# A change to a kernel

A Trainium2 kernel in Tile. Each change is traced through the code before it is run; then its result is given, and at the end why.

## The inputs

From the reference program:

~~~python
D_MODEL = 1024
BATCH = 1
SEQ = 512
DEPTH = 1
CHUNK = 64
POOL_WINDOWS = (2, 4, 8, 16)
N_POOL_GROUPS = len(POOL_WINDOWS)
POOL_WIDTH = D_MODEL // 2
POOL_GROUP_DIM = POOL_WIDTH // N_POOL_GROUPS
SSM_HEAD_DIM = 64
SSM_WIDTH = 3 * D_MODEL // 2
SSM_HEADS = SSM_WIDTH // SSM_HEAD_DIM
SSM_GROUPS = 4
SSM_STATE = 128
CONV_WIDTH = 4
MIX_WIDTH = POOL_WIDTH + SSM_WIDTH
CONV_CHANNELS = SSM_WIDTH + 2 * SSM_GROUPS * SSM_STATE
IN_PROJ_WIDTH = POOL_WIDTH + SSM_WIDTH + CONV_CHANNELS + SSM_HEADS
D_FF = 2816
FFN_RES_WEIGHT = 0.5
N_SUBLAYERS = 3
NORM_EPS = 1e-5
kernel_name = "hybrid_pool_ssd_macaron_adaln_block"
_first_inputs = setup_inputs
~~~

The reference program's inputs, by name, type and shape:

~~~text
x: float32 [1, 512, 1024]
c: float32 [1, 1024]
w_ada: float32 [1, 1024, 9216]
b_ada: float32 [1, 9216]
norm_g: float32 [1, 3, 1024]
ffn1_in: float32 [1, 1024, 5632]
ffn1_out: float32 [1, 2816, 1024]
w_in: float32 [1, 1024, 4632]
w_pool: float32 [1, 4, 128, 128]
pool_scale: float32 [1, 512]
conv_w: float32 [1, 4, 2560]
conv_b: float32 [1, 2560]
dt_bias: float32 [1, 24]
a_log: float32 [1, 24]
d_skip: float32 [1, 24]
ssm_norm_g: float32 [1, 1536]
w_out: float32 [1, 2048, 1024]
ffn2_in: float32 [1, 1024, 5632]
ffn2_out: float32 [1, 2816, 1024]
final_g: float32 [1024]
~~~

## The kernel

This version passes the check below. Parts that the changes do not touch are left out, as marked.

~~~python
from contextlib import ExitStack
import numpy as np
import concourse.bass as bass
import concourse.tile as tile
from concourse import mybir
F32 = mybir.dt.float32
F32R = mybir.dt.float32r
I32 = mybir.dt.int32
AF = mybir.ActivationFunctionType
ALU = mybir.AluOpType
PSUM = bass.MemoryType.PSUM
P = 128
NT = 512
HT = 256
KD = 8
NPAIR = 22
PORTIONS = ((0, 8), (8, 16), (16, 22))
NHEAD = 24
NG = 4
NCHK = 4
EPS = 1e-5
NSTART = 3
LATE1 = 2
LATE2 = 2
# ... lines 25 to 37 stand in the diff
WARM3 = 2
BOOST = 2
SUMS_IN = 1
TURN = 7
FILL_IN = 6
SPREAD_IN = 4
LAST_KS = (10, 11, 12, 3, 2, 1, 0, 13, 14, 15)
ORDER = 'd0 B0 C0 x0 x1 x2 B1 z4 C1 x3 z5 x4 x5 B2 z6 C2 x6 z7 x7 x8 z8 z9 B3 C3 x9 z10 x10 x11 z11 p3 p2 p1 p0'
# ... lines 46 to 52 left out
FULL = (0, NT)
HALF_A, HALF_B = (0, HT), (HT, NT)
# ... lines 55 to 69 left out
K_CNT = 256
K_SEL = 282
NCONST = K_SEL + NHEAD
class Weights:
    def __init__(self, nc, pool, units, big):
        self.nc, self.pool, self.units, self.big = nc, pool, units, big
        self.raw, self.split = [], []
# ... lines 77 to 92 stand in the diff
            i = len(self.split)
            _, count, width, extra = self.units[i]
# ... lines 95 to 104 stand in the diff
                    lo = self.pool.tile([P, KD * P], F32R, name="w_lo", tag="w_lo", bufs=RING)
                r = raw[:, c:c + n]
                nc.scalar.copy(out=hi[:, :n], in_=r)
                if between:
                    between()
# ... lines 110 to 115 stand in the diff
        used = max(u for u in range(len(self.units) + 1) if self.first[u] <= self.done)
# ... lines 117 to 123 stand in the diff
                self.done = self.at
            self.unit += 1
            self.ensure(self.unit + 1)
            self.fill()
        part = self.split[self.unit][self.at - self.first[self.unit]]
        self.at += 1
        return part
    def take(self, n, hold=False):
        return [self.next(hold) for _ in range(n)]
    def release(self, n, fill=True):
        self.done += n
        if fill:
            self.fill()
class Norm:
# ... lines 138 to 143 stand in the diff
        with self.blk.tc.high_priority():
            self.root = self.blk.roots(self.blk.accs[sl], sl, KD * P)
    def stats(self, sl):
        self.rs[sl] = self.blk.spread(self.root)
# ... lines 148 to 154 stand in the diff
        self.blk.nc.scalar.activation(out=xs, in_=xs, func=AF.Copy, scale=self.blk.vec[:, C_FG + k:C_FG + k + 1])
    def finish(self):
        blk, nc = self.blk, self.blk.nc
        chunks = range(HALF_B[0] // P, HALF_B[1] // P)
        n = len(chunks)
        banks = [[blk.bank() for _ in range(2)] for _ in chunks]
        todo = [(k, j) for k in range(KD) for j in range(n)]
        def turn(count):
            for k, j in todo[:count]:
                c = chunks[j]
                o = k % 4 * P
                nc.tensor.transpose(out=banks[j][k // 4][:, o:o + P], in_=blk.x[:, k, c * P:(c + 1) * P],
                                    identity=blk.ident)
            del todo[:count]
        turn(TURN)
        ps = blk.bank()
        for i, acc in enumerate(blk.accs[HALF_B]):
            blk.token_sums(ps, i * n, [acc], chunks)
        turn(len(todo))
        v, y, t, u = blk.root_tiles(n)
        count = KD * P
        V = nc.vector
        V.tensor_scalar(out=v, in0=ps[:, 0:n], scalar1=1.0 / count, scalar2=EPS, op0=ALU.mult, op1=ALU.add)
        V.scalar_tensor_tensor(out=v, in0=ps[:, n:2 * n], scalar=1.0 / count, in1=v, op0=ALU.mult, op1=ALU.add)
        blk.inv_root(v, y, t, u)
        stores = []
        for j, i in ((0, 0), (0, 1), (1, 0), (1, 1)):
            o = blk.big()
# ... lines 183 to 186 left out
            stores.append((blk.a["out1"][j * P:(j + 1) * P, i * NT:(i + 1) * NT], o))
        for dst, o in stores:
            nc.sync.dma_start(out=dst, in_=o)
    def apply(self, sl, k):
        blk = self.blk
        o = blk.x[:, k, slice(*sl)]
        blk.nc.vector.scalar_tensor_tensor(out=o, in0=o, scalar=blk.vec[:, C_FG + k:C_FG + k + 1], in1=self.rs[sl],
                                           op0=ALU.mult, op1=ALU.mult)
        blk.nc.sync.dma_start(out=blk.a["out0"][:, k, :], in_=o)
class Block:
    def __init__(self, ctx, tc, a):
        self.tc, self.nc, self.a = tc, tc.nc, a
        self.sb = ctx.enter_context(tc.tile_pool(name="sb", bufs=1))
        self.ps = ctx.enter_context(tc.tile_pool(name="ps", bufs=1, space=PSUM))
        self.W = Weights(self.nc, self.sb, self.plan(), self.big)
    def big(self, dt=F32):
        return self.sb.tile([P, NT], dt, name="big", tag="big", bufs=NBIG)
    def tmp(self, dt=F32):
        return self.sb.tile([P, NT], dt, name="tmp", tag="tmp", bufs=NTMP)
    def sq(self):
        return self.sb.tile([P, NT], F32, name="sq", tag="sq", bufs=NSQ)
    def bank(self, tag="mm"):
        return self.ps.tile([P, NT], F32, name="ps_" + tag, tag="all", bufs=8)
    def new_act(self):
        return self.big(F32R), self.big(F32R)
    def new_h(self):
        return [self.new_act() for _ in range(KD)]
    def plan(self):
        a = self.a
        u = [(a["w1s"][k], 2 * NSTART, P, False) for k in range(KD)]
        def stream(ap):
            n = ap.shape[1] // P
            for t in range(0, n, KD):
# ... lines 220 to 228 stand in the diff
        ffn(1, NSTART)
        halves(a["w_inH"])
        for kind, i in self.mixer_order():
            if kind == "in":
                u.append((a["w_in"][i], KD, P, False))
            elif kind != "dt" and i == 0:
                stream(a["w_out" + kind[3:]])
        halves(a["ffn2_inH"])
        ffn(2, 2)
        return u
    @staticmethod
    def mixer_order():
        def tile(name):
            kind, i = name[0], int(name[1:])
# ... lines 243 to 262 stand in the diff
        self.nc.scalar.copy(out=hi[:, s], in_=src[:, :n])
        eng = self.nc.gpsimd if pool else self.nc.vector
        eng.tensor_tensor(out=lo[:, s], in0=src[:, :n], in1=hi[:, s].bitcast(F32), op=ALU.subtract)
    def accumulate(self, acc, q):
        self.nc.gpsimd.tensor_tensor(out=acc, in0=acc, in1=q, op=ALU.add)
    def inv_root(self, v, y, t, u):
        V = self.nc.vector
        V.tensor_scalar(out=y.bitcast(I32), in0=v.bitcast(I32), scalar1=-0.5, scalar2=float(0x5F3759DF),
                        op0=ALU.mult, op1=ALU.add)
        V.tensor_tensor(out=t, in0=y, in1=y, op=ALU.mult)
        V.tensor_tensor(out=t, in0=t, in1=v, op=ALU.mult)
        V.tensor_scalar(out=u, in0=t, scalar1=0.375, scalar2=-1.25, op0=ALU.mult, op1=ALU.add)
        V.tensor_tensor(out=u, in0=u, in1=t, op=ALU.mult)
        V.scalar_tensor_tensor(out=y, in0=u, scalar=1.875, in1=y, op0=ALU.add, op1=ALU.mult)
        V.tensor_tensor(out=t, in0=y, in1=y, op=ALU.mult)
        V.scalar_tensor_tensor(out=t, in0=t, scalar=-0.5, in1=v, op0=ALU.mult, op1=ALU.mult)
        V.scalar_tensor_tensor(out=y, in0=t, scalar=1.5, in1=y, op0=ALU.add, op1=ALU.mult)
# ... lines 280 to 284 left out
    def root_tiles(self, n):
        return [self.sb.tile([P, NCHK], F32, name="root", tag="root", bufs=8)[:, :n] for _ in range(4)]
    def roots(self, accs, sl, count):
        chunks = range(sl[0] // P, sl[1] // P)
        ps = self.bank()
# ... lines 290 to 292 left out
        self.nc.vector.tensor_scalar(out=v, in0=ps[:, 0:n], scalar1=1.0 / count, scalar2=EPS,
                                     op0=ALU.mult, op1=ALU.add)
        self.inv_root(v, y, t, u)
        return y
    def spread(self, y):
        n = y.shape[1]
        ps = self.bank()
# ... lines 300 to 303 left out
    def square_into(self, src, sl, acc, first):
        s = slice(*sl)
        if first:
            self.nc.scalar.activation(out=acc[:, s], in_=src, func=AF.Square)
            return
        q = self.sq()[:, :sl[1] - sl[0]]
        self.nc.scalar.activation(out=q, in_=src, func=AF.Square)
        self.accumulate(acc[:, s], q)
    def ada_load(self, k):
        ws = []
        for q in range(4):
            w = self.big()
            self.nc.sync.dma_start(out=w, in_=self.a["ada0"][k, q])
            ws.append(w)
        self.W.load(k + 1)
        return ws
    def ada_first(self, ws):
        nc = self.nc
        pa = self.bank()
        for d in range(KD):
            o = 32 * (d % 4)
            nc.tensor.matmul(pa[o:o + 32, 0:HT], lhsT=self.sc32[:, d, :],
                             rhs=ws[d // 2][:, (d % 2) * HT:(d % 2 + 1) * HT], start=d < 4, stop=d >= 4)
        row = self.tmp()
        nc.scalar.copy(out=row[:, :HT], in_=pa[:, :HT])
        return row
    def ada_turn(self, k, row):
        nc = self.nc
        pt = self.bank()
# ... lines 333 to 336 left out
        nc.vector.tensor_reduce(out=m, in_=pt[:, :HT].rearrange("p (j q r) -> p j q r", j=2, r=32)[:, :, :, 0],
                                axis=mybir.AxisListType.X, op=ALU.add)
        nc.vector.scalar_tensor_tensor(out=self.gs[:, 0, k:k + 1], in0=self.mod[:, 1, k:k + 1],
                                       scalar=self.ng[:, 0, k:k + 1], in1=self.gb[:, k:k + 1],
                                       op0=ALU.mult, op1=ALU.add)
        nc.vector.tensor_tensor(out=m[:, 0:1], in0=m[:, 0:1], in1=self.bada[:, 0, k:k + 1], op=ALU.add)
    def ada_rest(self):
        nc, V = self.nc, self.nc.vector
        steps = [(j, h, q) for j in (2, 4, 3, 5, 7, 6, 8) for h in range(2) for q in range(KD)]
        ws = {}
        def load(i):
            if i < len(steps):
                j, h, q = steps[i]
                ws[i] = self.big()
                nc.sync.dma_start(out=ws[i], in_=self.a["ada"][j - 2, h, q])
        def finish(j):
            m = self.mod[:, j, :]
            V.tensor_tensor(out=m, in0=m, in1=self.bada[:, j, :], op=ALU.add)
            sub, typ = divmod(j, 3)
            if typ == 1:
                V.scalar_tensor_tensor(out=self.gs[:, sub, :], in0=m, scalar=1.0, in1=self.ng[:, sub, :],
                                       op0=ALU.add, op1=ALU.mult)
            elif typ == 2 and sub != 1:
                V.tensor_scalar(out=m, in0=m, scalar1=0.5, scalar2=None, op0=ALU.mult)
        for i in range(PREADA):
            load(i)
        acc = turn = late = None
        for i, (j, h, q) in enumerate(steps):
            load(i + PREADA)
            if late and self.pumps > late[1]:
                finish(late[0])
                late = None
            if turn and self.pumps > turn[1]:
                self.ada_row(*turn[0])
                if turn[0][1] == 1:
                    late = turn[0][0], self.pumps
                turn = None
            if q == 0:
                acc = self.big()
                V.tensor_scalar(out=acc, in0=ws.pop(i), scalar1=self.sc[:, q:q + 1], scalar2=None, op0=ALU.mult)
            else:
                V.scalar_tensor_tensor(out=acc, in0=ws.pop(i), scalar=self.sc[:, q:q + 1], in1=acc,
                                       op0=ALU.mult, op1=ALU.add)
            if q == KD - 1:
                turn = (j, h, acc), self.pumps
            yield
        while self.pumps == turn[1]:
            yield
        self.ada_row(*turn[0])
        at = self.pumps
        if late:
            finish(late[0])
        while self.pumps == at:
            yield
        finish(turn[0][0])
    def ada_row(self, j, h, acc):
        nc = self.nc
        ps = self.bank("y")
# ... lines 395 to 397 left out
        row = self.tmp()
        nc.scalar.copy(out=row[:, 0:P], in_=ps[:, 0:P])
        for i in range(4):
            o = 64 * h + 16 * i
            nc.sync.dma_start(out=self.mod[o:o + 16, j, :],
                                in_=row[32 * i:32 * i + 1, 0:P].rearrange("o (p k) -> o p k", k=KD))
    def pump(self, n):
# ... lines 405 to 422 stand in the diff
            nc.vector.scalar_tensor_tensor(out=lo[:, s], in0=t, scalar=shift, in1=hi[:, s].bitcast(F32),
                                           op0=ALU.add, op1=ALU.subtract)
    def add_out(self, ps, m, sl, gate, stats):
        n = sl[1] - sl[0]
        xs = self.x[:, m, sl[0]:sl[1]]
        self.nc.vector.scalar_tensor_tensor(out=xs, in0=ps[:, :n], scalar=self.mod[:, gate, m:m + 1], in1=xs,
                                            op0=ALU.mult, op1=ALU.add)
        if stats == "last":
# ... lines 431 to 433 left out
        elif stats:
            self.square_into(xs, sl, self.sacc, m == 0)
    def out_full(self, m, acts, gate, stats, mid=None):
        ps = self.bank()
        self.product(ps, None, acts, mid=mid)
        return lambda: self.add_out(ps, m, FULL, gate, stats)
    def out_halves(self, ms, acts, gate, norm, spread):
        nk, n = len(acts), len(ms)
        self.accs = {}
        ws = []
        todo = list(range(KD))
        def stats(time):
            if time >= spread and HALF_A not in norm.rs:
                norm.stats(HALF_A)
        for sl in (HALF_A, HALF_B):
            prev = None
            for i, m in enumerate(ms):
                ps = self.bank()
                if sl == HALF_A:
                    ws.append(self.W.take(nk, hold=True))
                self.product(ps, ws[i], acts, sl, mid=(lambda f: stats(i + f)) if sl == HALF_B else None)
                if prev:
                    self.add_out(*prev, sl, gate, True)
                    if sl == HALF_B:
                        norm.scale(prev[1])
                prev = ps, m
                if sl == HALF_A:
                    self.W.fill(BOOST)
                    continue
                self.W.release(nk, False)
                if i == 0:
                    norm.sums(HALF_A)
                stats(i + 1)
                if HALF_A in norm.rs:
                    for k in todo[:-(-len(todo) // (n - i))]:
                        norm.apply(HALF_A, todo.pop(0))
            with self.tc.high_priority():
                self.add_out(*prev, sl, gate, "last")
# ... lines 472 to 478 stand in the diff
                if sl == HALF_A:
                    self.W.auto = False
                    ws += self.W.take(n, hold=True)
                    self.W.auto = True
                if sl == HALF_A and k == FILL_IN:
                    self.W.fill()
                for i in range(n):
                    self.mm3(pss[i], ws[n * k + i], norm.h[k], sl, k == 0, k == KD - 1)
                if sl == HALF_B and k % 2:
                    self.W.release(2 * n)
                if sl == HALF_A and k == SUMS_IN:
                    norm.sums(HALF_B)
                if sl == HALF_A and k == SPREAD_IN:
                    norm.stats(HALF_B)
# ... lines 493 to 498 stand in the diff
        sa = self.tmp()[:, :n]
        nc.scalar.activation(out=sa, in_=pa[:, :n], func=AF.Silu)
# ... lines 501 to 518 stand in the diff
            for m in range(late if last else KD):
                self.out_full(m, acts, gate, last)()
                self.pump(pumps[1])
            if last:
                self.pump(1000)
                norm = norm()
                for m in range(late):
                    norm.scale(m)
                self.out_halves(range(late, KD), acts, gate, norm, spread)
    def start(self):
        E = mybir.EngineType
        with self.tc.manual_schedule(engines={E.PE, E.Activation, E.DVE, E.Pool, E.SP}):
            return self.first_pairs()
    def first_pairs(self):
        nc, sb, a = self.nc, self.sb, self.a
        V, S = nc.vector, nc.scalar
        vec = sb.tile([P, NVEC], F32, name="vec")
        cst = sb.tile([P, NCONST], F32, name="cst")
        self.wpool = sb.tile([P, NT], F32, name="wpool")
        self.x = sb.tile([P, KD, NT], F32, name="x")
# ... lines 539 to 553 left out
        self.gs = sb.tile([P, 3, KD], F32, name="gs")
        self.sacc = sb.tile([P, NT], F32, name="sacc")
        t = self.tmp()
        S.activation(out=t[:, 0:1], in_=ones[:, 0:1], func=AF.Silu)
        bank = self.bank()
        def warm(n):
            for _ in range(n):
                nc.tensor.matmul(bank[:, 0:P], lhsT=ones, rhs=ones, start=True, stop=True)
        warm(WARM)
        accs = [self.sacc, self.big()]
        self.gb = sb.tile([P, KD], F32, name="gb")
        psum = self.bank()
        for k in range(KD):
            acc = accs[k % 2 or k == 6]
            if k < 2:
                S.activation(out=acc, in_=self.x[:, k, :], func=AF.Square)
            else:
                q = self.tmp()
                S.activation(out=q, in_=self.x[:, k, :], func=AF.Square)
                V.tensor_tensor(out=acc, in0=acc, in1=q, op=ALU.add)
# ... lines 574 to 576 left out
        S.activation(out=self.sc32, in_=vec[:, C_C:C_C + KD].broadcast_to([P, KD, 32]), func=AF.Silu)
        S.activation(out=self.sc, in_=vec[:, C_C:C_C + KD], func=AF.Silu)
        V.scalar_tensor_tensor(out=self.gb, in0=self.bada[:, 1, :], scalar=1.0, in1=self.ng[:, 0, :],
                               op0=ALU.add, op1=ALU.mult)
        self.token_sums(psum, NCHK, [(accs[1], 0)], range(NCHK))
        v, y, t, u = self.root_tiles(NCHK)
        V.tensor_scalar(out=v, in0=psum[:, 0:NCHK], scalar1=1.0 / (KD * P), scalar2=EPS, op0=ALU.mult, op1=ALU.add)
        V.scalar_tensor_tensor(out=v, in0=psum[:, NCHK:2 * NCHK], scalar=1.0 / (KD * P), in1=v,
                               op0=ALU.mult, op1=ALU.add)
        self.inv_root(v, y, t, u)
        loads, rows = {}, {}
        h = self.new_h()
        def load(k):
            if k < KD:
                loads[k] = self.ada_load(k)
            else:
# ... lines 593 to 601 stand in the diff
        first(0)
        rs = self.spread(y)
        warm(WARM3)
        n0 = self.tmp()
        def between():
            self.ada_turn(0, rows[0])
            V.tensor_tensor(out=n0, in0=self.x[:, 0, :], in1=rs, op=ALU.mult)
        self.W.ensure(1, between)
        gs, shift = self.gs[:, 0, 0:1], self.mod[:, 0, 0:1]
        hi, lo = h[0]
        S.activation(out=hi, in_=n0, func=AF.Identity, scale=gs, bias=shift)
        V.scalar_tensor_tensor(out=n0, in0=n0, scalar=gs, in1=hi.bitcast(F32), op0=ALU.mult, op1=ALU.subtract)
        V.tensor_scalar(out=lo, in0=n0, scalar1=shift, scalar2=None, op0=ALU.add)
        pss = [self.bank() for _ in range(2 * NSTART)]
        T = nc.tensor
        for k in range(KD):
            load(k + 3)
            ws = self.W.take(2 * NSTART)
            for i, ps in enumerate(pss):
                if k == 0:
                    T.matmul(ps, lhsT=ws[i][0], rhs=h[0][0], start=True, stop=False)
                    T.matmul(ps, lhsT=ws[i][1], rhs=h[0][0], start=False, stop=False)
                else:
                    self.mm3(ps, ws[i], h[k], FULL, False, k == KD - 1)
                if i == 0 and k == 0:
                    first(1)
                if i == (3 if k == 0 else 1) and k < KD - 1:
                    self.W.ensure(k + 2)
                    prepare(k + 1)
                if k == 0 and i == 2 * NSTART - 1:
                    for w, p in zip(ws, pss):
                        T.matmul(p, lhsT=w[0], rhs=h[0][1], start=False, stop=False)
                if i == 2 * NSTART - 1 and k < KD - 2:
# ... lines 635 to 640 stand in the diff
            self.glu(pss[2 * j], pss[2 * j + 1], FULL, gs[j])
        self.bg, self.pumps = self.ada_rest(), 0
        nc.sync.dma_start(out=cst, in_=a["cst"])
# ... lines 644 to 650 stand in the diff
        u, s = self.big(), self.tmp()
        nc.scalar.mul(out=s, in_=ps, mul=1.0 / win)
        nc.scalar.copy(out=u, in_=ps)
        step = 1
        while step < win:
            d = self.tmp()
            G.tensor_tensor(out=d[:, step:], in0=s[:, step:], in1=s[:, :NT - step], op=ALU.add)
            G.tensor_copy(out=d[:, :step], in_=s[:, :step])
            s, step = d, 2 * step
        e = win - 1
        G.tensor_tensor(out=s[:, :e], in0=s[:, :e], in1=self.cst[:, K_CNT + e - 1 - i:K_CNT + 2 * e - 1 - i], op=ALU.mult)
        G.tensor_tensor(out=u, in0=s, in1=u, op=ALU.subtract)
        return u
    def pool_out(self, i, d, act):
        nc = self.nc
        ps = self.bank("t")
        nc.tensor.matmul(ps, lhsT=self.wpool[:, i * P:(i + 1) * P], rhs=d, start=True, stop=True)
        m = self.tmp()
        nc.scalar.activation(out=m, in_=ps, func=AF.Identity, scale=self.vec[:, C_PS + i:C_PS + i + 1])
        self.split(m, *act)
    def dt_all(self, ps):
        nc, V, S, T = self.nc, self.nc.vector, self.nc.scalar, self.nc.tensor
        sb = self.sb
        raw = self.tmp()
        S.copy(out=raw, in_=ps)
        yield
        pt = self.bank()
        NC = NCHK * NHEAD
        for c in range(NCHK):
            T.matmul(pt[:, c * NHEAD:(c + 1) * NHEAD], lhsT=raw[:, c * P:(c + 1) * P],
# ... lines 681 to 688 left out
        both = sb.tile([P, NCHK + 1, NHEAD], F32, name="both")
        e, ea = both[:, :NCHK], both[:, NCHK]
        V.tensor_copy(out=ea, in_=self.vec[:, C_AL:C_AL + NHEAD])
        V.tensor_tensor(out=xb, in0=pt[:, :NC].rearrange("p (c h) -> p c h", h=NHEAD),
                        in1=rep(self.vec[:, C_DTB:C_DTB + NHEAD]), op=ALU.add)
        V.scalar_tensor_tensor(out=e, in0=xb, scalar=-1.0, in1=xb, op0=ALU.mult, op1=ALU.min)
        S.activation(out=both, in_=both, func=AF.Exp)
        yield
        V.tensor_scalar(out=r, in0=e, scalar1=2.0, scalar2=None, op0=ALU.add)
        V.reciprocal(out=r, in_=r)
        V.tensor_tensor(out=s, in0=e, in1=r, op=ALU.mult)
        V.tensor_tensor(out=s2, in0=s, in1=s, op=ALU.mult)
        V.tensor_scalar(out=p, in0=s2, scalar1=1.0 / 15, scalar2=None, op0=ALU.mult)
        for n in (13, 11, 9, 7, 5, 3):
            V.scalar_tensor_tensor(out=p, in0=p, scalar=1.0 / n, in1=s2, op0=ALU.add, op1=ALU.mult)
        V.scalar_tensor_tensor(out=p, in0=p, scalar=1.0, in1=s, op0=ALU.add, op1=ALU.mult)
        V.tensor_scalar(out=xb, in0=xb, scalar1=0.0, scalar2=None, op0=ALU.max)
        self.dt = col("dt")
        V.scalar_tensor_tensor(out=self.dt, in0=p, scalar=2.0, in1=xb, op0=ALU.mult, op1=ALU.add)
        a2 = self.big().rearrange("p (c h) -> p c h", h=P)
# ... lines 709 to 713 left out
        pc = self.bank("t")
        T.matmul(pc[:, 0:NC], lhsT=self.tri, rhs=a2[:, :, 0:NHEAD], start=True, stop=True)
        pe = self.bank("t")
        T.matmul(pe[:, 0:NC], lhsT=self.ones, rhs=a2[:, :, 0:NHEAD], start=True, stop=True)
        pr = self.bank("t")
        for c in range(NCHK):
            T.matmul(pr[:, c * P:(c + 1) * P], lhsT=a2[:, c, :], rhs=self.tri, start=True, stop=True)
        self.ncs = col("ncs")
        S.mul(out=flat(self.ncs), in_=pc[:, 0:NC], mul=-1.0)
        self.dst = col("dst")
        V.tensor_tensor(out=flat(self.dst), in0=pe[:, 0:NC], in1=flat(self.ncs), op=ALU.add)
        S.activation(out=self.dst, in_=self.dst, func=AF.Exp)
        self.dec = col("dec")
        S.activation(out=flat(self.dec), in_=pe[:, 0:NC], func=AF.Exp)
        self.csr = sb.tile([P, NT], F32R, name="csr")
        S.copy(out=self.csr, in_=pr)
        V.tensor_tensor(out=self.csr[32:56, :], in0=pr[32:56, :], in1=self.csr[32:56, :].bitcast(F32),
                        op=ALU.subtract)
        self.sel = sb.tile([P, NHEAD], F32R, name="sel")
        S.copy(out=self.sel, in_=self.cst[:, K_SEL:K_SEL + NHEAD])
        self.maskr = sb.tile([P, P], F32R, name="maskr")
        S.copy(out=self.maskr, in_=self.cst[:, K_MASK:K_MASK + P])
        self.idr = sb.tile([P, P], F32R, name="idr")
        self.tc.keep_in_program_order(S.copy(out=self.idr, in_=self.ident))
    def conv(self, i, ps):
        V, S = self.nc.vector, self.nc.scalar
        acc = self.big()
        def tap(j):
            return self.cwh[:, 4 * i + j:4 * i + j + 1]
        S.activation(out=acc, in_=ps, func=AF.Identity, scale=tap(3), bias=self.cwh[:, 80 + i:81 + i])
        for s in range(1, 4):
            V.scalar_tensor_tensor(out=acc[:, s:], in0=ps[:, :NT - s], scalar=tap(3 - s), in1=acc[:, s:],
                                   op0=ALU.mult, op1=ALU.add)
        t = self.tmp()
        S.activation(out=t, in_=acc, func=AF.Tanh)
        V.scalar_tensor_tensor(out=acc, in0=t, scalar=1.0, in1=acc, op0=ALU.add, op1=ALU.mult)
# ... lines 750 to 764 left out
    def head(self, g):
        S, T, c_ = self.nc.scalar, self.nc.tensor, self.c_
# ... lines 767 to 771 left out
        S.copy(out=btok, in_=pt)
# ... lines 773 to 776 left out
        S.copy(out=sc, in_=pt)
        self.grp[g] = {"btok": btok, "sc": sc, "ct": ct, "y": []}
    def one(self, p):
        V, S, T, G, c_, v4 = self.nc.vector, self.nc.scalar, self.nc.tensor, self.nc.gpsimd, self.c_, self.v4
# ... lines 781 to 800 left out
        V.tensor_tensor(out=v4(xd), in0=v4(pt), in1=heads(self.dt), op=ALU.mult)
        xe = st["xe"] = self.tmp()
        V.tensor_tensor(out=v4(xe[:, :3 * P]), in0=v4(xd[:, :3 * P]), in1=heads(self.dst, 0, 3), op=ALU.mult)
        for e in st["e"]:
            V.tensor_tensor(out=e, in0=e, in1=sc, op=ALU.mult)
        selp = st["selp"] = self.sb.tile([P, 2, 64], F32R, name="selp", tag="selp", bufs=2)
        G.tensor_copy(out=selp, in_=self.cst[:, K_SEL + h0:K_SEL + h0 + 2].broadcast_to([P, 2, 64]))
    def two(self, p):
        V, S, T, c_, v4 = self.nc.vector, self.nc.scalar, self.nc.tensor, self.c_, self.v4
# ... lines 810 to 823 left out
        S.copy(out=s[:, c_(0)], in_=pst[:, c_(0)])
        ec = st["ec"] = self.tmp()
        S.activation(out=ec[:, :3 * P], in_=pe[:, :3 * P], func=AF.Exp)
        for c in (1, 2):
            V.tensor_tensor(out=v4(s[:, c_(c)]), in0=v4(s[:, c_(c - 1)]), in1=heads(self.dec, c, c + 1), op=ALU.mult)
            V.tensor_tensor(out=s[:, c_(c)], in0=s[:, c_(c)], in1=pst[:, c_(c)], op=ALU.add)
        V.scalar_tensor_tensor(out=xs, in0=xs, scalar=self.vec[:, C_DS + p:C_DS + p + 1], in1=yd,
                               op0=ALU.mult, op1=ALU.add)
    def three(self, p):
        V, S, T, G, c_ = self.nc.vector, self.nc.scalar, self.nc.tensor, self.nc.gpsimd, self.c_
        st, gr = self.pair_st.pop(p), self.grp[p // 3]
        y, ec = st["xs"], st["ec"]
        yo = self.bank("y")
        for c in range(3):
            T.matmul(yo[:, c_(c)], lhsT=st["s"][:, c_(c)], rhs=gr["ct"][:, c_(c + 1)], start=True, stop=True)
        V.tensor_tensor(out=ec[:, :3 * P], in0=ec[:, :3 * P], in1=yo[:, :3 * P], op=ALU.mult)
        self.accumulate(y[:, P:], ec[:, :3 * P])
        G.tensor_tensor(out=y, in0=y, in1=self.z.pop(p), op=ALU.mult)
        gr["y"].append(y)
    def squares(self, p):
        gr = self.grp[p // 3]
        if p % 3 == 0:
            gr["acc"] = self.big()
        self.square_into(gr["y"][p % 3], FULL, gr["acc"], p % 3 == 0)
    def group_sums(self, g):
        gr = self.grp[g]
        gr["root"] = self.roots([(gr["acc"], 0)], FULL, 4 * 3 * P)
    def group_norm(self, g):
        gr = self.grp.pop(g)
        rs = self.spread(gr["root"])
        for i, y in enumerate(gr["y"]):
            q = 3 * g + i
            self.nc.vector.scalar_tensor_tensor(out=y, in0=y, scalar=self.sgh[:, q:q + 1], in1=rs,
                                                op0=ALU.mult, op1=ALU.mult)
            self.acts[4 + q] = self.new_act()
            self.split(y, *self.acts[4 + q])
    def mixer(self, norm, after):
        V = self.nc.vector
        self.z, self.convd, self.grp, self.pair_st = {}, {}, {}, {}
        acts = self.acts = {}
        h = norm.h
# ... lines 865 to 872 left out
        self.in_halves(4, norm, z_halves)
        plan = []
        def at(time, f, *args):
            plan.append((time, f, args))
            plan.sort(key=lambda e: e[0])
        def until(time):
            while plan and plan[0][0] <= time:
                _, f, args = plan.pop(0)
                f(*args)
        for p, s in enumerate(STARTS):
# ... lines 883 to 885 left out
            for d, f in zip(STAGES, (self.one, self.two, self.three, self.squares)):
# ... lines 887 to 890 left out
        def pool(i, ps):
            d = self.pool_mix(i, ps)
            def later():
                acts[i] = self.new_act()
                self.pool_out(i, d, acts[i])
# ... lines 896 to 898 left out
        for n, (kind, i) in enumerate(order):
            until(n)
            if kind in ("dt", "in"):
                ps = self.bank()
                if kind == "dt":
                    for part in range(2):
                        for k in range(KD):
                            o = 32 * (k % 4)
                            self.nc.tensor.matmul(ps[o:o + 32, :], lhsT=self.wdt[:, k * 32:(k + 1) * 32],
                                                  rhs=h[k][part].bitcast(F32), start=part == 0 and k < 4,
                                                  stop=part == 1 and k >= 4)
# ... lines 910 to 913 left out
                self.product(ps, None, h, mid=lambda f: until(n + f))
                if i < 4:
                    at(n + EVAC, pool, i, ps)
                elif i < 16:
                    at(n + EVAC, self.silu_z, i - 4, ps, FULL)
                else:
                    at(n + EVAC, conv, i - 16, ps)
            else:
                ks = range(4, 10) if kind == "outA" else LAST_KS
                at(n + 1, self.out_full(i, [acts[k] for k in ks], 5, kind == "outB", lambda f: until(n + f)))
        until(len(order))
# ... lines 925 to 944 stand in the diff
    m, l = np.arange(P)[:, None], np.arange(P)[None, :]
    c[:, K_TRI:K_TRI + P] = m <= l
    c[:, K_MASK:K_MASK + P] = np.where(m <= l, 0.0, -1e30)
    at = K_CNT
    for win in (2, 4, 8, 16):
        c[:, at:at + win - 1] = win / np.arange(1, win, dtype=np.float32)
        at += win - 1
# ... lines 952 to 954 left out
def arrange(inputs):
    v = {n: np.asarray(a) for n, a in inputs.items()}
    a = {}
    a["x"] = v["x"][0].T.reshape(KD, P, NT).transpose(1, 0, 2)
    def cols(t):
        return t.reshape(-1, P).T
# ... lines 961 to 966 left out
    assert a["vec"].shape == (P, NVEC)
    a["cst"] = constants()
    wa = v["w_ada"][0].reshape(KD, P, 9, KD, P)
    a["ada0"] = wa[:, :, 0:2].transpose(3, 1, 0, 2, 4).reshape(KD, P, 4, NT).transpose(0, 2, 1, 3)
    a["ada"] = wa[:, :, 2:].transpose(2, 0, 1, 4, 3).reshape(7, KD, P, 2, NT).transpose(0, 3, 1, 2, 4)
# ... lines 972 to 977 left out
    a["w1s"] = a["ffn1_in"][:2 * NSTART].reshape(2 * NSTART, P, KD, P).transpose(2, 1, 0, 3).reshape(KD, P, -1)
    a["ffn2_in"] = w_in(v["ffn2_in"])
    for f in (1, 2):
        for i, (p0, p1) in enumerate(PORTIONS):
            a["ffn%d_out%d" % (f, i)] = w_out(v["ffn%d_out" % f], range(p0, p1))
# ... lines 983 to 987 left out
    a["ffn2_inH"] = a["ffn2_in"][0:4].reshape(4, P, 4, 2, P).transpose(2, 1, 3, 0, 4).reshape(4, P, KD * P)
    a["w_dt"] = np.zeros((P, KD, 32), np.float32)
    a["w_dt"][:, :, :NHEAD] = wi[:, 36 * P:].reshape(KD, P, NHEAD).transpose(1, 0, 2)
    a["w_dt"] = a["w_dt"].reshape(P, -1)
    a["w_pool"] = v["w_pool"][0].transpose(1, 0, 2).reshape(P, NT)
    return {n: np.ascontiguousarray(t) for n, t in a.items()}
# ... lines 994 to 1000 stand in the diff
        aps[name] = nc.dram_tensor("in_%s_dram" % name, t.shape, mybir.dt.from_np(t.dtype), kind="ExternalInput").ap()
    aps["out0"] = nc.dram_tensor("out_0_dram", (P, KD, HT), F32, kind="ExternalOutput").ap()
    aps["out1"] = nc.dram_tensor("out_1_dram", (HT, KD * P), F32, kind="ExternalOutput").ap()
    with tile.TileContext(nc) as tc, tc.manual_schedule(engines={mybir.EngineType.PE}), ExitStack() as ctx:
        Block(ctx, tc, aps).run()
    r = run_bass_kernel_spmd(nc, [arrays], core_ids=[0])
    first, second = (r.results[0]["out_%d_dram" % i] for i in range(2))
    return np.concatenate([first.transpose(1, 0, 2).reshape(KD * P, HT).T, second])[None]
~~~

## The check

Each version is built for the chip and then run in the instruction-level simulator with its race detector on. The run must end, and the outputs must be finite and agree with the reference within bounds. A version can fail by a data race, a semaphore race, a deadlock, NaN or inf, wrong values, a read of memory that it has not written, or a refusal by the build. The simulator fills memory that was never written with NaN and refuses most reads of bytes that still belong to an earlier tile. Tile gives a tile its slot at its first write; tiles of one tag take their slots in the order in which the code first writes them, while other ready work may be reordered; a deadlock over slots is found when the kernel is built. The race detector takes semaphore waits and drains, with what follows from them, as order. Queue order serves between TensorE's matmuls and transposes, except in the row-tile case below; on another engine it does not order a compute instruction's write after an earlier compute instruction's read, whatever the distance. It also counts as data races, when nothing orders them, two engines on one PSUM bank and 32-partition quadrant, reads included; two matmuls from different row tiles of one tiling mode into one bank and quadrant; and two Pool instructions in which different Q7 cores both read or both write the same 16 partitions, the cores being counted from each operand's start partition. A wait on an engine's compute instruction covers its earlier compute instructions. Most reads of SBUF or PSUM bytes last written under another tensor's name are refused, padding included.

## Change 1, to the kernel above

~~~diff
--- before.py
+++ after.py
@@ -25,13 +25,15 @@
 MLATE = 5
 SPREAD1, SPREAD2, SPREAD3 = 3.6, 1.8, 2.4
 RING = 5
-RAW = 3
+RAW = 4
+NSUM = 2
+LOADS = 5
 AHEAD = 3
 NBIG = 50
 NSQ = 2
 NTMP = 8
 PREADA = 5
-PUMPS = (6, 1)
+PUMPS = (4, 3)
 WARM = 22
 WARM1 = 0
 WARM2 = 3
@@ -77,16 +79,40 @@
         self.first, self.ring = [0], [0]
         for _, count, _, extra in units:
             self.first.append(self.first[-1] + count)
-            self.ring.append(self.ring[-1] + (not extra))
+            self.ring.append(self.ring[-1] + (extra is not True))
         self.at = self.done = 0
         self.unit = -1
         self.auto = False
+        self.rawout = self.sumout = 0
+    def raw_tile(self, ap):
+        raw = self.pool.tile([P, KD * P], F32, name="w_raw", tag="w_raw", bufs=RAW)
+        self.nc.sync.dma_start(out=raw[:, :ap.shape[1]], in_=ap)
+        return raw
+    def sums(self, a, b):
+        G = self.nc.gpsimd
+        t = self.pool.tile([P, 3, NT], F32, name="w_sum", tag="w_sum", bufs=NSUM)
+        a11, a12, a21, a22 = a[:, :NT], a[:, NT:], b[:, :NT], b[:, NT:]
+        G.tensor_tensor(out=t[:, 0], in0=a21, in1=a22, op=ALU.add)
+        G.tensor_tensor(out=t[:, 1], in0=t[:, 0], in1=a11, op=ALU.subtract)
+        G.tensor_tensor(out=a21, in0=a11, in1=a21, op=ALU.subtract)
+        G.tensor_tensor(out=t[:, 2], in0=a12, in1=t[:, 1], op=ALU.subtract)
+        return t
     def load(self, upto):
         while len(self.raw) < min(upto, len(self.units)):
-            ap, count, width, _ = self.units[len(self.raw)]
-            raw = self.pool.tile([P, KD * P], F32, name="w_raw", tag="w_raw", bufs=RAW)
-            self.nc.sync.dma_start(out=raw[:, :count * width], in_=ap)
-            self.raw.append(raw)
+            ap, count, width, extra = self.units[len(self.raw)]
+            if extra in (True, False):
+                if self.rawout + 1 > RAW:
+                    return
+                self.rawout += 1
+                self.raw.append(self.raw_tile(ap))
+            elif extra == 0.5:
+                if self.rawout + 2 > RAW or self.sumout + 1 > NSUM:
+                    return
+                self.rawout += 2
+                self.sumout += 1
+                a, b = self.raw_tile(ap[0]), self.raw_tile(ap[1])
+                t = self.sums(a, b)
+                self.raw += [a, t[:, 0:2].rearrange("p c n -> p (c n)"), b, t[:, 2]]
     def ensure(self, upto, between=None):
         nc = self.nc
         while len(self.split) < min(upto, len(self.units)):
@@ -95,10 +121,10 @@
             self.load(i + 1)
             raw, self.raw[i] = self.raw[i], None
             parts = []
-            step = NT if extra else KD * P
+            step = NT if extra is True else KD * P
             for c in range(0, count * width, step):
                 n = min(step, count * width - c)
-                if extra:
+                if extra is True:
                     hi, lo = self.big(F32R), self.big(F32R)
                 else:
                     hi = self.pool.tile([P, KD * P], F32R, name="w_hi", tag="w_hi", bufs=RING)
@@ -110,6 +136,11 @@
                 nc.vector.tensor_tensor(out=lo[:, :n], in0=r, in1=hi[:, :n].bitcast(F32), op=ALU.subtract)
                 parts += [(hi[:, j:j + width], lo[:, j:j + width]) for j in range(0, n, width)]
             self.split.append(parts)
+            if extra in (True, False):
+                self.rawout -= 1
+            elif extra == 3.5:
+                self.rawout -= 2
+                self.sumout -= 1
     def fill(self, more=0):
         if not self.auto:
             return
@@ -117,7 +148,7 @@
         want = min(self.unit + 1 + AHEAD + more, len(self.units))
         while len(self.split) < want and self.ring[len(self.split) + 1] - self.ring[used] <= RING:
             self.ensure(len(self.split) + 1)
-        self.load(min(self.unit + AHEAD + RAW + more, len(self.split) + RAW))
+        self.load(min(self.unit + AHEAD + LOADS + more, len(self.split) + LOADS))
     def next(self, hold=False):
         if self.first[self.unit + 1] == self.at:
             if not hold:
@@ -138,6 +169,7 @@
     def __init__(self, blk, sub):
         self.blk, self.sub, self.rs = blk, sub, {}
         self.h = [None] * KD
+        self.whole = [None] * KD
     def scale(self, k):
         pass
     def sums(self, sl):
@@ -148,7 +180,11 @@
     def apply(self, sl, k):
         if self.h[k] is None:
             self.h[k] = self.blk.new_act()
-        self.blk.modulate(self.sub, k, sl, self.rs[sl], self.h, k % 2 == 1)
+            if self.sub == 2:
+                self.whole[k] = self.blk.big()
+        self.blk.modulate(self.sub, k, sl, self.rs[sl], self.h, k % 2 == 1, self.whole[k])
+    def combine(self):
+        return [self.blk.combine(k, self.whole) for k in range(KD // 2)]
 class Final(Norm):
     def scale(self, k):
         xs = self.blk.x[:, k, slice(*HALF_B)]
@@ -220,9 +256,11 @@
                 e = min(t + KD, n)
                 u.append((ap[:, t * P:e * P], e - t, P, False))
         def ffn(f, first):
+            w = a["ffn%d_in" % f]
             for pi, (p0, p1) in enumerate(PORTIONS):
-                for t in range(2 * max(p0, first), 2 * p1):
-                    u.append((a["ffn%d_in" % f][t], KD, P, False))
+                for j in range(max(p0, first), p1):
+                    u.append(((w[2 * j], w[2 * j + 1]), KD, P, 0.5))
+                    u.extend((None, n, P, part) for n, part in ((KD, 1.5), (KD, 2.5), (KD // 2, 3.5)))
                 stream(a["ffn%d_out%d" % (f, pi)])
         def halves(ap):
             u.extend((ap[i], KD, P, True) for i in range(4))
@@ -243,20 +281,72 @@
             return ("dt", 0) if kind == "d" else ("in", {"p": 0, "z": 4, "x": 16, "B": 28, "C": 32}[kind] + i)
         return ([tile(n) for n in ORDER.split()] + [("outA", m) for m in range(KD)]
                 + [("outB", m) for m in range(MLATE)])
-    def mm3(self, ps, w, act, sl, first, last):
+    def mm3(self, ps, w, act, sl, first, last, again=False):
         hi, lo = w
         ahi, alo = act
         s = slice(*sl)
         o = ps[0:hi.shape[1], 0:sl[1] - sl[0]]
         T = self.nc.tensor
-        T.matmul(o, lhsT=hi, rhs=ahi[:, s], start=first, stop=False)
-        T.matmul(o, lhsT=hi, rhs=alo[:, s], start=False, stop=False)
-        T.matmul(o, lhsT=lo, rhs=ahi[:, s], start=False, stop=last)
+        T.matmul(o, lhsT=hi, rhs=ahi[:, s], start=first, stop=False, skip_group_check=again)
+        T.matmul(o, lhsT=hi, rhs=alo[:, s], start=False, stop=False, skip_group_check=again)
+        T.matmul(o, lhsT=lo, rhs=ahi[:, s], start=False, stop=last, skip_group_check=again)
     def product(self, ps, ws, acts, sl=FULL, mid=None):
         for k, act in enumerate(acts):
             if mid:
                 mid(k / len(acts))
             self.mm3(ps, ws[k] if ws else self.W.next(), act, sl, k == 0, k == len(acts) - 1)
+    def combine(self, k, src):
+        G, V = self.nc.gpsimd, self.nc.vector
+        a, b = src[k], src[k + KD // 2]
+        la, lb = slice(*HALF_A), slice(*HALF_B)
+        t, u = self.tmp(), self.tmp()
+        V.tensor_tensor(out=t[:, la], in0=a[:, lb], in1=a[:, la], op=ALU.subtract)
+        V.tensor_tensor(out=t[:, lb], in0=b[:, lb], in1=t[:, la], op=ALU.subtract)
+        G.tensor_tensor(out=u[:, la], in0=b[:, lb], in1=a[:, lb], op=ALU.subtract)
+        G.tensor_tensor(out=u[:, lb], in0=b[:, la], in1=t[:, lb], op=ALU.subtract)
+        both = self.new_act(), self.new_act()
+        self.split(t, *both[0])
+        self.split(u, *both[1])
+        return both
+    def quad(self, h, tq):
+        V, S, W = self.nc.vector, self.nc.scalar, self.W
+        n = KD // 2
+        low, up = h[:n], h[n:]
+        t12, t34 = [t[0] for t in tq], [t[1] for t in tq]
+        def block(ps, ws, acts, sl, first):
+            for k in range(n):
+                self.mm3(ps, ws[k], acts[k], sl, first and k == 0, k == n - 1, True)
+        x, y, z = self.bank(), self.bank("t"), self.bank("y")
+        one, two = self.tmp(), self.tmp()
+        la, lb = slice(*HALF_A), slice(*HALF_B)
+        wa = W.take(2 * n, hold=True)
+        block(x, wa[:n], low, HALF_A, True)
+        S.copy(out=one[:, la], in_=x[:, la])
+        block(y, wa[n:], up, HALF_A, True)
+        V.tensor_tensor(out=one[:, la], in0=one[:, la], in1=y[:, la], op=ALU.add)
+        W.release(2 * n, False)
+        ws = W.take(2 * n, hold=True)
+        block(x, ws[n:], t12, HALF_B, False)
+        S.copy(out=one[:, lb], in_=x[:, la])
+        block(z, ws[:n], t12, HALF_A, True)
+        S.copy(out=two[:, lb], in_=z[:, la])
+        W.release(2 * n, False)
+        wb = W.take(2 * n, hold=True)
+        block(x, wb[:n], t34, HALF_A, False)
+        V.tensor_tensor(out=two[:, lb], in0=two[:, lb], in1=x[:, la], op=ALU.add)
+        block(z, W.take(n, hold=True), up, HALF_B, False)
+        V.tensor_tensor(out=one[:, lb], in0=one[:, lb], in1=z[:, la], op=ALU.add)
+        block(x, wb[n:], t34, HALF_B, False)
+        W.release(3 * n)
+        return one, two, x
+    def quad_pair(self, h, tq, g):
+        V, S = self.nc.vector, self.nc.scalar
+        one, two, x = self.quad(h, tq)
+        la, lb = slice(*HALF_A), slice(*HALF_B)
+        S.activation(out=one, in_=one, func=AF.Silu)
+        V.tensor_tensor(out=two[:, lb], in0=one[:, lb], in1=two[:, lb], op=ALU.mult)
+        V.tensor_tensor(out=two[:, la], in0=one[:, la], in1=x[:, la], op=ALU.mult)
+        self.split(two, *g)
     def split(self, src, hi, lo, sl=FULL, pool=False):
         s = slice(*sl)
         n = sl[1] - sl[0]
@@ -405,18 +495,18 @@
         self.pumps += 1
         for _ in range(n):
             next(self.bg, None)
-    def modulate(self, sub, k, sl, rs, h, pool):
+    def modulate(self, sub, k, sl, rs, h, pool, whole=None):
         nc = self.nc
         n = sl[1] - sl[0]
         s = slice(*sl)
         gs, shift = self.gs[:, sub, k:k + 1], self.mod[:, 3 * sub, k:k + 1]
         hi, lo = h[k]
         t = self.tmp()[:, :n]
-        if pool:
+        if pool or whole is not None:
             nc.vector.tensor_tensor(out=t, in0=self.x[:, k, s], in1=rs, op=ALU.mult)
-            h32 = self.tmp()[:, :n]
+            h32 = self.tmp()[:, :n] if whole is None else whole[:, s]
             nc.scalar.activation(out=h32, in_=t, func=AF.Identity, scale=gs, bias=shift)
-            self.split(h32, hi, lo, sl, pool=True)
+            self.split(h32, hi, lo, sl, pool=pool)
         else:
             nc.vector.scalar_tensor_tensor(out=t, in0=self.x[:, k, s], scalar=gs, in1=rs, op0=ALU.mult, op1=ALU.mult)
             nc.scalar.activation(out=hi[:, s], in_=t, func=AF.Identity, bias=shift)
@@ -472,7 +562,7 @@
             if sl == HALF_B:
                 norm.scale(prev[1])
     def in_halves(self, n, norm, finish):
-        ws = []
+        ws, tq = [], None
         for sl in (HALF_A, HALF_B):
             pss = [self.bank() for _ in range(n)]
             for k in range(KD):
@@ -493,6 +583,9 @@
                     for kk in range(KD):
                         norm.apply(HALF_B, kk)
             finish(pss, sl)
+            if sl == HALF_A and norm.sub == 2:
+                tq = norm.combine()
+        return tq
     def glu(self, pa, pb, sl, g):
         nc = self.nc
         n = sl[1] - sl[0]
@@ -501,18 +594,12 @@
         g32 = self.tmp()[:, :n]
         nc.vector.tensor_tensor(out=g32, in0=sa, in1=pb[:, :n], op=ALU.mult)
         self.split(g32, g[0], g[1], sl)
-    def pair(self, h, g):
-        pa = self.bank()
-        self.product(pa, None, h)
-        pb = self.bank("t")
-        self.product(pb, None, h)
-        self.glu(pa, pb, FULL, g)
-    def ffn(self, h, gs, j, gate, norm, late, spread, pumps=(0, 0)):
+    def ffn(self, h, tq, gs, j, gate, norm, late, spread, pumps=(0, 0)):
         for pi, (p0, p1) in enumerate(PORTIONS):
             if pi:
                 gs = {i: self.new_act() for i in range(p0, p1)}
             for i in range(max(p0, j), p1):
-                self.pair(h, gs[i])
+                self.quad_pair(h, tq, gs[i])
                 self.pump(pumps[0])
             acts = [gs[i] for i in range(p0, p1)]
             last = pi == len(PORTIONS) - 1
@@ -593,9 +680,17 @@
                 self.W.load(k + 1)
         def first(k):
             rows[k] = self.ada_first(loads.pop(k))
+        sums, tq = {}, []
+        def whole(k):
+            sums[k] = self.big()
+            nc.gpsimd.tensor_tensor(out=sums[k], in0=h[k][0].bitcast(F32), in1=h[k][1].bitcast(F32), op=ALU.add)
+            if k >= KD // 2:
+                tq.append(self.combine(k - KD // 2, sums))
         def prepare(k):
             self.ada_turn(k, rows[k])
             self.modulate(0, k, FULL, rs, h, False)
+            if k > 1:
+                whole(k - 2)
         for k in range(3):
             load(k)
         warm(WARM2)
@@ -635,6 +730,7 @@
                     first(k + 2)
             if k > 5:
                 self.W.ensure(k + 4)
+                whole(k)
         self.W.auto = True
         gs = {j: self.new_act() for j in range(*PORTIONS[0])}
         for j in range(NSTART):
@@ -644,7 +740,7 @@
         nc.sync.dma_start(out=self.wpool, in_=a["w_pool"])
         self.wdt = sb.tile([P, KD * 32], F32, name="wdt")
         nc.sync.dma_start(out=self.wdt, in_=a["w_dt"])
-        return h, gs
+        return h, tq, gs
     def pool_mix(self, i, ps):
         nc, G = self.nc, self.nc.gpsimd
         win = 2 << i
@@ -925,20 +1021,20 @@
         assert not plan
         self.out_halves(range(MLATE, KD), [acts[k] for k in ks], 5, after(), SPREAD2)
     def run(self):
-        h, gs = self.start()
+        h, tq, gs = self.start()
         norms = {}
         def norm(sub):
             norms[sub] = Norm(self, sub)
             return norms[sub]
-        self.ffn(h, gs, NSTART, 2, lambda: norm(1), LATE1, SPREAD1, PUMPS)
+        self.ffn(h, tq, gs, NSTART, 2, lambda: norm(1), LATE1, SPREAD1, PUMPS)
         self.mixer(norms[1], lambda: norm(2))
         gs = {j: self.new_act() for j in range(*PORTIONS[0])}
         def glu_halves(pss, sl):
             for i in range(2):
                 self.glu(pss[2 * i], pss[2 * i + 1], sl, gs[i])
-        self.in_halves(4, norms[2], glu_halves)
+        tq = self.in_halves(4, norms[2], glu_halves)
         final = Final(self, 0)
-        self.ffn(norms[2].h, gs, 2, 8, lambda: final, LATE2, SPREAD3)
+        self.ffn(norms[2].h, tq, gs, 2, 8, lambda: final, LATE2, SPREAD3)
         final.finish()
 def constants():
     c = np.zeros((P, NCONST), np.float32)
@@ -994,7 +1090,7 @@
 def kernel(**inputs):
     import concourse.bacc as bacc
     from concourse.bass_utils import run_bass_kernel_spmd
-    nc = bacc.Bacc("TRN2", target_bir_lowering=False, num_devices=1)
+    nc = bacc.Bacc("TRN2", target_bir_lowering=False, num_devices=1, dynamic_dma_scratch_size=1024)
     arrays, aps = {}, {}
     for name, t in arrange(inputs).items():
         arrays["in_%s_dram" % name] = t
~~~

### Trace

1. The diff in order.
 - Constants: RAW 3→4, new NSUM=2 and LOADS=5, PUMPS (6,1)→(4,3). NBIG=50 and PREADA=5 are unchanged.
 - Weights: `raw_tile`, `sums` (tag w_sum, 6 KiB × 2, Pool writes) and the counters rawout/sumout in `load` and `ensure`.
 - Norm: `whole[k]`, one extra big per k for sub 2, and `combine`.
 - plan: each pair becomes four units of counts 8, 8, 8, 4.
 - mm3: `skip_group_check`. New `combine`, `quad`, `quad_pair`, with banks x, y, z and tags tmp and big.
 - modulate, in_halves, ffn and first_pairs carry `whole` and `tq`. `pair` is removed.
 - The DMA scratch becomes 1024.

2. Is the algebra right? With a, b as gate and up weights split by K halves, `sums` gives t0 = a21+a22 = S1, t1 = S1−a11 = S2, a21 ← a11−a21 = S3 and t2 = a12−S2 = S4. `combine` gives T1 = b12−b11, T2 = b22−T1, T3 = b22−b12 and b21−T2.
 - x starts as a11·b11; `one[:, la]` copies it and adds a12·b21, the gate for half A.
 - x then gains S2·T2 and is copied to `one[:, lb]`; z = S1·T1 goes to `two[:, lb]`.
 - x gains S3·T3 and is added to `two[:, lb]`, the up value for half B. z gains S4·b22 and is added to `one[:, lb]`, the gate for half B.
 - x gains a22·(b21−T2), the up value for half A.
 These are the seven Winograd products with correct signs, so the values agree.

3. Does restarting accumulation in x and z hold? Each `block` writes columns 0..255 of its bank. Only the first call passes start=True. The Trainium skill's PSUM page states that the bits stay set until the next first_mm, and that a synchronised read of a partial sum is allowed. The later calls therefore add.

4. Can `load` return early and leave `self.raw[i]` missing? `ensure` calls `load(i + 1)` with i = len(split). If unit i is unloaded, everything loaded has already been split. All four units of a pair are appended together, and 3.5 subtracts 2 and 1, so rawout = sumout = 0 at that point. The load goes through, and no index is missing.

5. Does the ring count hold under hold=True? A pair takes 8+8+8+4 = 28 parts and releases 8+8+12 = 28. After a stream read without hold, `done` lags by the last unit's parts (6 after first_pairs: done 42, at 48). A lagging `done` only makes `fill` more sparing, and `next` calls `ensure` regardless. At most two units of a pair are held at once, against RING = 5. It closes.

6. Are the Pool and Vector operands legal? `sums` and the Pool part of `combine` touch SBUF tiles only. Each Vector instruction in `quad` has a single PSUM operand. All start at partition 0, so Pool core k keeps the same partitions. The in-place write to a21 follows its read in t0, a tracked dependency. It closes.

7. Space: w_raw +4096 bytes and w_sum +12288 bytes make +16384. The scratch falls from 16384 to 1024, giving back 15360. The total includes tiles in left-out lines and cannot be formed.

8. How many "big" slots live in the first ffn? `new_h` holds 8 × 2 = 16. `combine` makes two `new_act` per k for four k, so `tq` holds 4 × 4 = 16. Both sets are read by every later quad: `low` and `up` by four blocks, `t12` and `t34` by the others. None is released before the last portion's last pair. That is 32 of NBIG = 50. The `sums` tiles of first_pairs end with `combine`.

9. What do gs and the background generator add? Each finished pair adds 2. Three pairs come from first_pairs, then `pump(4)` follows each quad_pair.
 - After pair 3: gs 8. Pump 1 loads ws0..4, then runs steps 0..3, loading ws5..8 and writing acc0.
 - After pair 4: gs 10. Pump 2 runs steps 4..7, loading ws9..12. acc0 is complete and `turn` is set.
 - After pair 5: gs 12. Live: 32 + 12 + ws8..12 (5) + acc0 = 50, exactly full.

10. Pump 3, step 8: `load(i + PREADA)` first writes ws13, the 51st. Can a slot come free? `ada_row(*turn[0])` is traced just after and reads acc0 on PE. It stands before quad 6 in PE order and does not need ws13, so acc0 is released and ws13 gets its slot. This one closes.

11. Next in the same step: `acc = self.big()` followed by `V.tensor_scalar(out=acc, in0=ws.pop(i), ...)`. Live now: h 16 + tq 16 + gs 12 + ws8..13 (6) = 50, and acc1 is the 51st. Which holder can leave?
 - ws8 is freed only by the instruction that writes acc1.
 - ws9..13 are read by instructions that add into acc1 or come after it.
 - gs 0..5 are read by `out_full` after pair 7, and PE order puts quads 6 and 7 before it. `out_full` also needs gs[6] and gs[7], big tiles whose first write comes after acc1's in the tag order.
 - h and tq are read through the last portion, which lies behind the same `out_full`.
 No holder can release before acc1 is written, and acc1 cannot be written before a release.

12. Can reordering help? Other ready work may move, but tiles of one tag are first written in code order, so gs[6] and ws14 cannot pass acc1, and an earlier start of a reader does not help because ws8's reader is the blocked instruction. Before the change there was no `tq`, so the same point needed 51 − 16 = 35 slots. The cycle follows from the sixteen added tiles with NBIG unchanged.

13. The second ffn, briefly: while HALF_B weights (16), h (16) and whole (8) are live, `combine` can pass 50. The HALF_B matmuls do not need tq and can drain the weights. No earlier failure arises there.

14. Weighing: arithmetic, accumulation, ring and raw accounting close. The space total stays open but unproven. The slot cycle at acc1 in pump 3 holds on every schedule and is found when the kernel is built. The forecast is a deadlock over "big" slots.

Verdict before the run: it deadlocks (chance of passing: 7 in 100).

### Result

The version deadlocked.

~~~text
DeadlockException: Deadlock detected!
Tile selp_5634 (needed by I-5635, InstTensorCopy from kernel.py::903) is waiting for a slot of tag 'selp' (without tag= or offset=, a tile's tag is its name) of pool 'sb' (bufs=2); all of that tag's slots are held by selp_5286, selp_5459.
Tile big_1180 (needed by I-1181, InstTensorScalarPtr from kernel.py::466) is waiting for a slot of tag 'big' (without tag= or offset=, a tile's tag is its name) of pool 'sb' (bufs=50); all of that tag's slots are held by big_1030, big_1033, big_1036, big_1039, big_1167, big_159, big_160, big_161, big_162, big_163, big_164, big_165, big_166, big_167, big_168, big_169, big_170, big_171, big_172, big_173, big_174, big_568, big_569, big_570, big_571, big_627, big_628, big_629, big_630, big_663, big_664, big_665, big_666, big_701, big_702, big_703, big_704, big_709, big_710, big_711, big_712, big_7 [cut]
Tile w_hi_1557 (needed by I-1559, InstTensorCopy from kernel.py::133) is waiting for a slot of tag 'w_hi' (without tag= or offset=, a tile's tag is its name) of pool 'sb' (bufs=5); all of that tag's slots are held by w_hi_1358, w_hi_1394, w_hi_1438, w_hi_1474, w_hi_1517.
Tile w_raw_1563 (needed by I-1564, InstDMACopy from kernel.py::89) is waiting for a slot of tag 'w_raw' (without tag= or offset=, a tile's tag is its name) of pool 'sb' (bufs=4); all of that tag's slots are held by w_raw_1398, w_raw_1442, w_raw_1478, w_raw_1561.
If the tiles on a line above must be live at the same time, raise bufs= for their tag or give some of them another tag.
  line 1100, in kernel: with tile.TileContext(nc) as tc, tc.manual_schedule(engines={mybir.EngineType.PE}), ExitStack() as ctx:
~~~

## Trying a fix

Step 11 found this: `big_1180` is acc1, blocked at bufs=50 behind `h`, `tq`, `gs` and `ws`; the holder list is cut. Portions of seven pairs with PREADA 2 fit. Separately, `PUMPS = (4, 3)` finishes gate 2 only at pump 6, after `add_out` reads it.

~~~diff
--- before.py
+++ after.py
@@ -15,5 +15,5 @@
 KD = 8
 NPAIR = 22
-PORTIONS = ((0, 8), (8, 16), (16, 22))
+PORTIONS = ((0, 7), (7, 12), (12, 16), (16, 22))
 NHEAD = 24
 NG = 4
@@ -33,6 +33,6 @@
 NSQ = 2
 NTMP = 8
-PREADA = 5
-PUMPS = (4, 3)
+PREADA = 2
+PUMPS = (8, 2)
 WARM = 22
 WARM1 = 0
~~~

The peak becomes h 16 + tq 16 + gs 14 + ws 3 + acc 1 = 50. Eight steps per pair finish gate 2 at pump 4, before the first `out_full`; two per output keep rows aligned. The last portion stays six pairs, so its held weights still fit the ring. Weights and outputs follow PORTIONS. Left-out lines that assume three portions, the tight `in_halves` slots around `combine`, and the unproven space total remain risks, as do faults hidden by the early deadlock. Chance of passing: 57 in 100.

The patched version passed the check.

The run confirms that the version builds, within slots and space, and passes with four portions, `PREADA = 2` and `PUMPS = (8, 2)`; it was not run on a chip. The patch cures the slot cycle for the check. It gives up prefetch depth in `ada_rest`, the change's `PUMPS` values and the split into three portions: each `ffn` now makes eight more `out_full` calls. No run tested either hunk alone, so the gate-2 fault rests on the count.

## Why change 1 failed

The deciding rule, that tiles of one tag are first written in code order, comes from the check. Before the change no `tq` existed: even `h` 16, a full `gs` 16, six `ws` and two acc tiles make 40 of 50.

The second fault, which no run showed alone, is one of traced order. A reader traced before a tile's last write gets the earlier value, and no wait mends that. With `PUMPS` (4, 3), step 15 falls in pump 4, the second `ada_row` for j = 2 in pump 5 and `finish(2)` in pump 6. The first `out_full(...)()` stands between pumps 5 and 6, so `add_out` would read `self.mod[:, 2]` without the bias and the factor 0.5. Under (6, 1), `finish(2)` fell in pump 5, after pair 7. Under (8, 2) with seven pairs in the first portion it falls in pump 4, after pair 6.

On a chip. The build stops while the instructions are being ordered, so no program exists and nothing reaches a chip.

On a chip. The build stops while the instructions are being ordered, so no program exists and nothing reaches a chip.

The trace in hindsight. Step 11 decided it, on the counts of steps 8 to 10; the message confirms it. Step 12's "the same point needed 51 − 16 = 35 slots" is false: under the old `PUMPS` (6, 1), step 8 falls in pump 2 with acc0 not yet turned, so 16 + 10 + 6 + 2 = 34. Step 10 rests on left-out lines of `ada_row` for the matmul that reads acc0. Step 8's "`low` and `up` by four blocks" is false: of the seven blocks in `quad`, one reads `low`, two read `up`, and four read `t12` or `t34`; the slot count does not depend on it. Step 2 is right about the seven products. No step counted when gate 2 is finished, so step 14's "arithmetic" closes too early: gate 2 would be read unfinished. Step 7's space total stays uncounted, but the patched version, with the same tile sizes and `bufs`, passed the build. Step 13's second `ffn` closed there too; up to its `combine` calls only `gs[0]` and `gs[1]` are written, with either split into portions.

To carry over. When a change adds tiles that live through a whole phase to a tag shared with an interleaved background generator, count that tag's live slots at each generator step, and ask whether every holder's last reader stands behind the blocked first write; one holder that can be released lets the write go on. When the generator's pace changes too, count at which pump each of its results is finished, and compare that with its first reader.
